# A change to a kernel

A Trainium2 kernel in raw Bass. Each change is traced through the code before it is run; then its result is given, and at the end why.

## The inputs

From the reference program:

~~~python
D_MODEL = 1024
BATCH = 1
SEQ = 256
DEPTH = 2
N_DENSE = (DEPTH + 1) // 2
N_MOE = DEPTH // 2
MLA_HEADS = 8
MLA_NOPE = 64
MLA_ROPE = 32
MLA_QK = MLA_NOPE + MLA_ROPE
MLA_V = 64
MLA_Q_RANK = D_MODEL // 4
MLA_KV_RANK = D_MODEL // 4
ROPE_BASE = 10000.0
Q_BLOCK = 128
GLA_HEADS = 4
GLA_DK = 64
GLA_DV = 128
GLA_GATE_RANK = 16
GLA_TAU = 16.0
GLA_CHUNK = 16
POOL_WINDOWS = (2, 4, 8, 16)
POOL_GROUP = 128
POOL_WIDTH = 4 * POOL_GROUP
N_BRANCH = 3
BRANCH_WIDTH = 512
D_FF = 2816
N_EXPERTS = 8
TOP_K = 2
D_EXPERT = 1408
EPS = 1e-6
IN_SPLITS = (MLA_Q_RANK, MLA_KV_RANK, MLA_ROPE,
             GLA_HEADS * GLA_DK, GLA_HEADS * GLA_DK, GLA_HEADS * GLA_DV, GLA_GATE_RANK, GLA_HEADS * GLA_DV,
             POOL_WIDTH, N_BRANCH * D_MODEL)
D_IN = sum(IN_SPLITS)
kernel_name = 'hybrid_mla_gla_pool_gated_moe'
_drawn_inputs = setup_inputs
def setup_inputs(seed: int = 0) -> dict:
    key = jax.random.key(seed)
    ks = jax.random.split(key, 32)
    f32 = jnp.float32
    def w(k, shape, fan_in):
        return jax.random.normal(k, shape, f32) * fan_in ** -0.5
    def gain(k, shape):
        return 1.0 + 0.05 * jax.random.normal(k, shape, f32)
    x = jax.random.normal(ks[0], (BATCH, SEQ, D_MODEL), f32)
    offset = jax.random.randint(ks[1], (BATCH, 1), 0, 1024, dtype=jnp.int32)
    positions = jnp.arange(SEQ, dtype=jnp.int32)[None, :] + offset
    return {
        'x': x,
        'positions': positions,
        'g_mix': gain(ks[2], (DEPTH, D_MODEL)),
        'w_in': w(ks[3], (DEPTH, D_MODEL, D_IN), D_MODEL),
        'g_cq': gain(ks[4], (DEPTH, MLA_Q_RANK)),
        'w_uq': w(ks[5], (DEPTH, MLA_Q_RANK, MLA_HEADS * MLA_QK), MLA_Q_RANK),
        'g_ckv': gain(ks[6], (DEPTH, MLA_KV_RANK)),
        'w_ukv': w(ks[7], (DEPTH, MLA_KV_RANK, MLA_HEADS * (MLA_NOPE + MLA_V)), MLA_KV_RANK),
        'g_qk_q': gain(ks[8], (DEPTH, MLA_QK)),
        'g_qk_k': gain(ks[9], (DEPTH, MLA_QK)),
        'w_gla_gate_up': w(ks[10], (DEPTH, GLA_GATE_RANK, GLA_HEADS * GLA_DK), GLA_GATE_RANK),
        'b_gla_gate': 0.1 * jax.random.normal(ks[11], (DEPTH, GLA_HEADS * GLA_DK), f32),
        'g_gla_out': gain(ks[12], (DEPTH, GLA_DV)),
        'w_pool': w(ks[13], (DEPTH, len(POOL_WINDOWS), POOL_GROUP, POOL_GROUP), POOL_GROUP),
        'pool_scale': gain(ks[14], (DEPTH, POOL_WIDTH)),
        'w_branch': w(ks[15], (DEPTH, N_BRANCH, BRANCH_WIDTH, D_MODEL), BRANCH_WIDTH),
        'w_out': w(ks[16], (DEPTH, D_MODEL, D_MODEL), D_MODEL),
        'g_ffn': gain(ks[17], (DEPTH, D_MODEL)),
        'w_ffn_gate': w(ks[18], (N_DENSE, D_MODEL, D_FF), D_MODEL),
        'w_ffn_up': w(ks[19], (N_DENSE, D_MODEL, D_FF), D_MODEL),
        'w_ffn_down': w(ks[20], (N_DENSE, D_FF, D_MODEL), D_FF),
        'w_router': w(ks[21], (N_MOE, D_MODEL, N_EXPERTS), D_MODEL),
        'w_exp_gate': w(ks[22], (N_MOE, N_EXPERTS, D_MODEL, D_EXPERT), D_MODEL),
        'w_exp_up': w(ks[23], (N_MOE, N_EXPERTS, D_MODEL, D_EXPERT), D_MODEL),
        'w_exp_down': w(ks[24], (N_MOE, N_EXPERTS, D_EXPERT, D_MODEL), D_EXPERT),
    }
def setup_inputs(seed=0):
    import zlib
    import numpy as np
    out = dict(_drawn_inputs(seed))
    spreads = {}
    factors = {'g_cq': 3.548, 'g_ckv': 2.795, 'g_qk_q': 4.46, 'g_qk_k': 4.525}
    for name, (base, spread) in spreads.items():
        noise = np.random.default_rng([zlib.crc32(name.encode()), seed]).standard_normal(out[name].shape)
        drawn = base * np.exp(spread * noise) if base else spread * noise
        out[name] = __import__('jax').numpy.asarray(drawn.astype(out[name].dtype))
    for name, factor in factors.items():
        out[name] = (out[name] * factor).astype(out[name].dtype)
    return out
~~~

## The kernel

This version passes the check below. Parts that the changes do not touch are left out, as marked.

~~~python
import concourse.bass as bass
from concourse import mybir
from contextlib import ExitStack
import numpy as np
D, T, DEPTH, P = 1024, 256, 2, 128
KD = D // P
TT = T // P
H, NOPE, ROPE, DV = 8, 64, 32, 64
QK = NOPE + ROPE
HALF = ROPE // 2
RANK = D // 4
KR = RANK // P
GH, GDK, GDV, GRANK, GC = 4, 64, 128, 16, 16
TAU = 16.0
LEVELS = 8
WINDOWS = (2, 4, 8, 16)
NG = len(WINDOWS)
NBR, BW = 3, 512
KB = BW // P
DFF, NE, DE = 2816, 8, 1408
# ... lines 21 to 35 left out
UNIT_LOADS = ["G0", "U0", "G1", "U1", "D0", "G2", "U2", "D1", "G3", "U3", "D2", "D3"]
NDENSE = DFF // UF
CAP = 96
# ... lines 39 to 90 left out
    bank, n = AUX[key]
    return bank, AUX_USES[bank] * r + n
SLOT, NSLOT = 3072, 4
# ... lines 94 to 96 left out
PARAMS = [("g_mix", DEPTH * KD), ("g_ffn", DEPTH * KD), ("g_cq", DEPTH * KR), ("g_ckv", DEPTH * KR),
          ("b_gla_gate", DEPTH * 2), ("g_gla_out", DEPTH), ("pool_scale", DEPTH * NG),
          ("g_qk_q", DEPTH), ("g_qk_k", DEPTH)]
PCOL, NPAR = {}, 0
for _n, _k in PARAMS:
    PCOL[_n] = NPAR
    NPAR += _k
LOADS = (["va", "vb", "cq", "ckv", "gq", "gk", "uq", "ukv", "oga", "ogb", "ua", "ub"]
# ... lines 105 to 108 left out
W_IN = {"va": (C_GV, 256), "vb": (C_GV + 256, 272), "cq": (C_Q, 256), "ckv": (C_KV, 288), "gq": (C_GQ, 256), "gk": (C_GK, 256),
# ... lines 110 to 114 left out
SPLIT_NO = {name: i for i, name in enumerate(SPLIT)}
READER = {**{x: x for x in W_IN}, "ckv": "ckv1", "ogb": "og1", "vb": "vb1", **{x: f"b{x[2]}{x[3]}1" for x in BRANCH_LOADS},
          "out2": "w01", "out3": "w11"}
HALF_K = {"oga": 0, "ogb": 1}
# ... lines 119 to 125 stand in the diff
    return [0, 0, mixer, NDENSE * per][segment]
def half_place(j):
    i = j // 2
    half = 0 if UNIT_LOADS[i][0] == "D" else j % 2
    same = [x for x in range(i % NSLOT, len(UNIT_LOADS), NSLOT) if half == 0 or UNIT_LOADS[x][0] != "D"]
    return half, len(same), same.index(i)
NB = 6
QUADS = [f"{a}{hf}" for a in range(TT) for hf in range(2)]
MIX_USES = (["hm00", "hm01", "va", "hm10", "hm11", "vb0", "vb1", "cq", "ckv0", "ckv1", "gq", "lt0", "lt1", "lr", "gk"]
# ... lines 135 to 143 left out
USES = [(L, u) for L in range(DEPTH) for u in MIX_USES]
# ... lines 145 to 147 left out
    for L, name in USES:
# ... lines 149 to 155 left out
def hybrid_trunk(nc, A, out):
# ... lines 157 to 159 left out
    ADD, SUB, MUL, MAX, MIN = ALU.add, ALU.subtract, ALU.mult, ALU.max, ALU.min
    ctx = ExitStack()
    with ctx:
        def sb(name, shape, dt=F32):
            return ctx.enter_context(nc.sbuf_tensor(name, shape, dt))
        def over(*wanted):
            with ExitStack() as tmp:
                return [tmp.enter_context(nc.sbuf_tensor(name, shape, dt)) for name, shape, dt in wanted]
        sems = {}
        def sem(name):
            if name not in sems:
                sems[name] = ctx.enter_context(nc.semaphore(name))
            return sems[name]
        ring = sb("ring", [P, NSLOT, SLOT])
        x_tok = sb("x_tok", [P, TT, D])
        hT, = over(("hT", [P, KD, T], F32))
        hTe, w_hi_last = over(("hTe", [P, TSLOTS, 2, KD, CAP], F32R), ("w_hi_last", [P, 1, SLOT // 2], F32R))
        h_hi = sb("h_hi", [P, KD, T], F32R)
        h_lo = sb("h_lo", [P, KD, T], F32R)
# ... lines 179 to 192 left out
        xn = big[:, 0:TT * D].rearrange("p (a d) -> p a d", a=TT)
        gain = big[:, TT * D:TT * D + D]
# ... lines 195 to 225 left out
        q = qk[0:QK, 0:2048].rearrange("p (h t) -> p h t", h=H)
        k = qk[0:QK, 2048:4096].rearrange("p (h t) -> p h t", h=H)
# ... lines 228 to 231 left out
        rns = sb("rns", [P, 2 * 2 * DEPTH + 2 * DEPTH])
# ... lines 233 to 237 left out
        ident = sb("ident", [P, P])
# ... lines 239 to 243 left out
        grope = sb("grope", [P, 2, DEPTH, ROPE])
        krt = sb("krt", [P, 2, TT, ROPE])
        invf = sb("invf", [P, HALF])
# ... lines 247 to 252 stand in the diff
        sloti = scr[:, PADW:PADW + CAP].bitcast(I32)
        attn = Pr[:, :, :].rearrange("p a j -> p (a j)")[:, 0:4 * T].rearrange("p (c x) -> p c x", c=2)
        attn_far = PT[:, :, :].rearrange("p a j -> p (a j)")[:, 0:2 * T].rearrange("p (c x) -> p c x", c=2)
# ... lines 256 to 263 left out
        def half_inv(L, a):
            x = 4 * DEPTH + 2 * L + a
            return rns[:, x:x + 1]
        def by_row(ap, n):
            return ap.unsqueeze(2).broadcast_to([P, TT, n])
        def every(ap, n):
            return ap.unsqueeze(1).broadcast_to([ap.shape[0], n, T])
# ... lines 271 to 287 left out
        wgu = rows3[0:GRANK, 0:DEPTH, :]
        posi = scr[:, 5 * T:5 * T + TT].bitcast(I32)
        posf = scr[:, 5 * T + TT:5 * T + 2 * TT]
        wr = sb("wr", [P, KD, NE])
# ... lines 292 to 300 left out
        PS = ctx.enter_context(nc.psum_tensor("PS", [P, 8, 512], F32))
# ... lines 302 to 305 left out
        def use(L, name):
            b, n = USE[(L, name)]
            return PS[:, b, :], sem(f"bank_full{b}"), sem(f"bank_free{b}"), n
# ... lines 309 to 315 left out
        def norm_block(w, a, c):
            return 4 * w + (a + 2 * c if w % 2 else 2 * a + c)
# ... lines 318 to 344 left out
        def round_hi(act, u, j, kind, n):
            b, uses = half_buffer(u, j)
            i = j // 2
            half, per, place = half_place(j)
            act.wait_ge(sem(f"half_full{i % NSLOT}{half}"), 16 * (per * n + per * NDENSE * kind + place + 1))
# ... lines 350 to 354 left out
        def rest_lo(dve, u, j):
# ... lines 356 to 359 left out
            dve.tensor_tensor(lo, ring[:, (j // 2) % NSLOT, w0:w0 + words], hi.bitcast(F32), SUB).then_inc(sem(f"lo_ready{b}"), 1)
# ... lines 361 to 377 left out
        def piece_done(eng, L, name, p):
# ... lines 379 to 385 left out
            elif last in GATE_LOADS:
# ... lines 387 to 392 left out
        def piece_of(L, name, p):
            n = PIECE_WORDS[name]
            s, _ = slot_of(L, name)
            return ring[:, s, p * n:(p + 1) * n], m_hi[:, p, 0:n], m_lo[:, p, 0:n]
        block = ctx.enter_context(nc.Block())
# ... lines 398 to 404 stand in the diff
            def mixer_read(L, name):
                if name in SPLIT:
                    sp.wait_ge(sem("m_lo_ready"), piece_no(L, name, PIECES - 1) + 1)
                    return
                _, full, _, n = use(L, LAST_USE[name])
                sp.wait_ge(full, n + 1)
            def unit_read(u, i):
                wait_lo(sp, u, 2 * i + 1)
            def mixer_load(L, name):
                s, _ = slot_of(L, name)
                i = LOADS.index(name)
                if i == NSLOT - 1 and L == 0:
                    sp.wait_ge(use(-1, "par")[1], 1)
                if i >= NSLOT:
                    mixer_read(L, LOADS[i - NSLOT])
                elif L > 0:
                    unit_read(dense_unit(NDENSE - 1), len(UNIT_LOADS) - NSLOT + i)
                def put(src, cols, first=0):
                    kk = src.shape[0] // P
                    dst = ring[:, s, first:first + kk * cols].rearrange("p (k c) -> p k c", k=kk)
                    sp.dma_start(dst, kp(src)).then_inc(sem(f"slot_full{s}"), 16)
# ... lines 426 to 433 stand in the diff
                    kh = HALF_K[name]
                    put(w_in[L, kh * 512:(kh + 1) * 512, c0:c0 + cn], cn)
                elif name in W_IN:
                    c0, cn = W_IN[name]
                    put(w_in[L, :, c0:c0 + cn], cn)
                elif name == "uq":
                    put(w_uq[L], H * QK)
                elif name == "ukv":
                    put(w_ukv[L], H * (NOPE + DV))
                elif name == "pool":
                    dst = ring[:, s, 0:NG * P].rearrange("p (g c) -> p g c", g=NG)
                    sp.dma_start(dst, A["w_pool"][L].rearrange("g p c -> p g c")).then_inc(sem(f"slot_full{s}"), 16)
                elif name[:2] == "br":
                    n, hf = int(name[2]), int(name[3])
                    put(A["w_branch"][L, n, :, hf * 512:(hf + 1) * 512], 512)
                elif name in GATE_LOADS:
                    j, kh = divmod(int(name[1:]), 2)
                    put(w_in[L, kh * 512:(kh + 1) * 512, C_G + j * 512:C_G + (j + 1) * 512], 512)
                else:
                    kh, c = divmod(int(name[3]), 2)
                    put(A["w_out"][L, kh * 512:(kh + 1) * 512, c * 512:(c + 1) * 512], 512)
            def unit_loads(kind, wg, wu, wd, x, uo):
                wg, wu, wd = wg[x], wu[x], wd[x]
                for i, name in enumerate(UNIT_LOADS):
                    s = i % NSLOT
                    g0, gn = GROUPS[int(name[1])]
                    words, _ = half_words(2 * i)
                    if i >= NSLOT:
                        unit_read((kind, uo), i - NSLOT)
                    elif isinstance(uo, int) and uo == 0:
                        mixer_read(kind, LOADS[max(x for x in range(NL) if x % NSLOT == i)])
                    else:
                        unit_read((kind, uo - 1), len(UNIT_LOADS) - NSLOT + i)
                    for half in range(2):
                        dst = ring[:, s, half * words:(half + 1) * words]
                        if name[0] == "D":
                            if half:
                                src = wd[g0 * P:(g0 + gn) * P, :].rearrange("(k p) c -> p k c", p=P)
                                dst = ring[:, s, 0:gn * D].rearrange("p (k c) -> p k c", k=gn)
                                sp.dma_start(dst, src).then_inc(sem(f"half_full{s}0"), 16)
                        else:
                            w = wg if name[0] == "G" else wu
                            rows = slice(half * D // 2, (half + 1) * D // 2)
                            src = w[rows, g0 * P:(g0 + gn) * P].rearrange("(k p) c -> p k c", p=P)
                            sp.dma_start(dst.rearrange("p (k c) -> p k c", k=KD // 2), src).then_inc(sem(f"half_full{s}{half}"), 16)
            for i, name in enumerate(LOADS):
# ... lines 480 to 485 stand in the diff
                          .then_inc(sem("pos_in"), 16)
                    for x, g in enumerate(("g_qk_q", "g_qk_k")):
                        for L in range(DEPTH):
                            sp.dma_start(grope[:, x, L, :], A[g][L:L + 1, NOPE:QK].broadcast_to([P, ROPE]))\
                              .then_inc(sem("grope_in"), 16)
            fg = A["w_ffn_gate"][0].rearrange("k (u c) -> u k c", c=UF)
            fu = A["w_ffn_up"][0].rearrange("k (u c) -> u k c", c=UF)
            fd = A["w_ffn_down"][0].rearrange("(u k) c -> u k c", k=UF)
            unit_loads(0, fg, fu, fd, 0, 0)
            with sp.Fori(1, NDENSE) as i:
# ... lines 496 to 498 left out
            eg, eu, ed = A["w_exp_gate"][0], A["w_exp_up"][0], A["w_exp_down"][0]
            unit_loads(1, eg, eu, ed, 0, 0)
            with sp.Fori(1, NE) as e:
                unit_loads(1, eg, eu, ed, e, e)
            sp.wait_ge(sem("passes_known"), 1)
            npass = sp.value_load(npi[0:1, 0:1], min_val=1, max_val=PASSES)
            with sp.If(npass > 1):
                with sp.Fori(1, npass) as r:
                    with sp.Fori(0, NE) as e:
                        unit_loads(1, eg, eu, ed, e, r * NE + e)
        @block.tensor
        def _(pe):
# ... lines 511 to 519 left out
            def wslot(s, kk, cols):
                return ring[:, s, 0:kk * cols].rearrange("p (k c) -> p k c", k=kk)
# ... lines 522 to 524 left out
            def turn_h(L, which, a, c):
                w = 2 * L + (which == "hf")
                bank, full = begin(L, f"{which}{a}{c}")
                if w == 2 * DEPTH - 1:
# ... lines 529 to 536 stand in the diff
            def spread(w):
                if w == 1:
                    pe.wait_ge(sem("gate_free0"), gate_no(1, 0))
                pe.wait_ge(sem("diag_ready"), w + 1)
                pe.matmul(PS[:, 6, 0:T], ones[:, :], rdiag, start=True, stop=True).then_inc(sem("rnb_full"), 1)
# ... lines 542 to 546 left out
            def by_pieces(L, name, groups, x_hi=h_hi, x_lo=h_lo, k0=0, total=KD, ahead={}, opening={}):
# ... lines 548 to 571 left out
            def token_after_token(L, name, dsts, fulls, x_hi=h_hi, x_lo=h_lo, k0=0, total=KD, between={}, source=None):
                cols = W_IN[name][1] if name in W_IN else 512
                per = PIECE_WORDS[name] // cols
                for a in range(TT):
                    for p in range(PIECES):
# ... lines 577 to 582 left out
                        for k in range(per):
# ... lines 584 to 586 left out
                            t = slice(a * P, (a + 1) * P)
# ... lines 588 to 601 left out
            def zeros(n, b):
                for _ in range(n):
                    pe.matmul(PS[:, b, :], zb[:, :], zb[:, :].unsqueeze(1).broadcast_to([P, 4, P]), start=True, stop=True,
                              skip_group_check=True)
            IDLE_BANK = USE[(-1, "par")][0]
# ... lines 607 to 614 stand in the diff
                if L == 0:
                    turn_h(L, "hm", 0, 0), turn_h(L, "hm", 0, 1)
                    zeros(MORE_ZEROS, IDLE_BANK)
                bank, full = begin(L, "va")
                token_after_token(L, "va", [bank[:, a * 256:(a + 1) * 256] for a in range(TT)], [None, full],
# ... lines 620 to 670 left out
                pe.wait_ge(sem("gu_in"), 16)
# ... lines 672 to 687 left out
                def gate(i, ahead={}):
# ... lines 689 to 691 left out
                    for a in range(TT):
                        groups.append((sem(f"gate_full{a}"), [(PS[:, 6 + a, :], 0, 512, a)]))
# ... lines 694 to 718 left out
                def near(v):
# ... lines 720 to 726 left out
                    for d in range(2):
                        for a in range(1 if v == LEVELS else TT):
                            for c, (bank, full) in enumerate(banks):
                                rows = slice(c * GDK, (c + 1) * GDK)
# ... lines 731 to 738 left out
                                else:
                                    o, half = (2 * d + a) * 64, P if v < LEVELS - 1 else 64
# ... lines 741 to 954 left out
            def first_gather(r, pair, tokens):
                e0, ne = BATCHES[0]
                n = ne * CAP
                for part, rows in enumerate((htok_hi, htok_lo)):
                    done = sem(("htok_hi_ready", "htok_lo_ready")[part])
                    for a in tokens:
                        pe.wait_ge(done, a + 1 if pair < KD // 4 else TT + a + 1)
# ... lines 962 to 968 left out
            def first_gathered(r, pairs):
                pe.wait_ge(sem("first_hi_copied"), KD // 2 * r + pairs)
                pe.wait_ge(sem("first_lo_copied"), KD // 2 * r + pairs)
# ... lines 972 to 1108 left out
        def _(pool):
            step = Chain(pool, sem("pool_step"))
            pool.memset(zb[:], 0.0).then_inc(sem("zeros_ready"), 1)
            pool.memset(ring[:, NSLOT - 1, 0:P], 0.0).then_inc(sem("rows_clear"), 1)
# ... lines 1113 to 1142 left out
            for L in range(DEPTH):
# ... lines 1144 to 1168 left out
                for g, w in enumerate(WINDOWS):
# ... lines 1170 to 1172 left out
                    pool.tensor_tensor(u[:, g, PADW:W], win[:, PADW:W], u[:, g, PADW:W], SUB).then_inc(sem("pooled"), 1)
# ... lines 1174 to 1184 left out
            for a in range(TT):
# ... lines 1186 to 1188 left out
                pool.dma_start(y[:, a, :], x_tok[:, a, :]).then_inc(sem("residual_out"), 16)
# ... lines 1190 to 1213 left out
            for r in range(1, PASSES):
                with pool.If(npass > r):
                    rows_added(r)
# ... lines 1217 to 1231 stand in the diff
                return bank, free
            def freed(L, name):
                _, _, free, n = use(L, name)
                act.wait_ge(free, n + 1)
            def pcol(name, i=0, rows=P):
                return par[0:rows, PCOL[name] + i:PCOL[name] + i + 1]
            def two(ap):
                return ap.rearrange("p (a t) -> p a t", a=2)
# ... lines 1240 to 1246 stand in the diff
                    piece_done(act, L, name, p)
                    raw, hi, _ = piece_of(L, name, p)
                    act.activation(hi, raw, ACT.Copy).then_inc(sem("m_hi_ready"), 1)
            FIRST, LAST = range(PIECES - 1), [PIECES - 1]
            def load_gain(w):
# ... lines 1252 to 1258 stand in the diff
            def roots(w):
                act.wait_ge(sem("squared"), 2 * w + 2)
                act.activation(inv_rms(w), ssn[:, :], ACT.Sqrt, bias=eps[:, 0:1], scale=1.0 / D).then_inc(sem("rn_ready"), 1)
            def high(w, a, c):
                bank, free = full(w // 2, f"{('hm', 'hf')[w % 2]}{a}{c}")
                x = bank.rearrange("p (k t) -> p k t", t=P)
# ... lines 1265 to 1275 stand in the diff
                act.activation(rnb[:, :], PS[:, 6, 0:T], ACT.Copy).then_inc(sem("rnb_set"), 1)
            def mixer(L):
                w = 2 * L
                if L:
# ... lines 1280 to 1286 stand in the diff
                    bank, free = full(-1, "par")
                    act.activation(par[:, :], bank[:, 0:NPAR], ACT.Copy).then_inc(free, 1)
                    freed(-1, "par")
                    c = PCOL["g_qk_q"]
                    act.activation(par[NOPE:QK, c:c + 2 * DEPTH], ones[NOPE:QK, 0:2 * DEPTH], ACT.Copy).then_inc(sem("gains_ready"), 1)
# ... lines 1292 to 1298 left out
                for a in range(TT):
                    act.activation(latsq[:, a, :], bank[:, a * RANK:(a + 1) * RANK], ACT.Square, scale=inv_rms(w, a),
# ... lines 1301 to 1303 left out
                for a in range(TT):
                    bank, _ = full(L, f"ckv{a}")
                    act.activation(latsq[:, 2 + a, :], bank[:, 0:RANK], ACT.Square, scale=inv_rms(w, a), accum_out=rl[:, 2 + a:3 + a])\
                       .then_inc(sem("latent_squares"), 1)
                act.wait_ge(sem("latent_squares"), 2 * L + 2)
                act.activation(rl[:, :], rl[:, :], ACT.Sqrt, bias=eps[:, 0:1], scale=1.0 / RANK).then_inc(sem("latent_roots"), 1)
                for a in range(TT):
# ... lines 1311 to 1313 left out
                    act.activation(krt[:, 0, a, :], bank[:, RANK:RANK + ROPE], ACT.Copy, scale=inv_rms(w, a)).then_inc(sem("kr_in"), 1)
                act.wait_ge(sem("latent_inverse"), L + 1)
                for a in range(TT):
                    bank, free = full(L, f"ckv{a}")
                    act.activation(latn[:, a, RANK:2 * RANK], bank[:, 0:RANK], ACT.Copy, scale=rl[:, 2 + a:3 + a]).then_inc(free, 1)
# ... lines 1319 to 1336 left out
                def out_gate(i):
# ... lines 1338 to 1340 left out
                    act.activation(th[:, :, :], two(bank), ACT.Tanh, scale=half_inv(L, i)).then_inc(sem("og_tanh"), 1)
# ... lines 1342 to 1354 left out
                act.activation(rk16[:, :], rk16[:, :], ACT.Sqrt, bias=eps[:, 0:1], scale=1.0 / QK).then_inc(sem("qk_roots"), 1)
# ... lines 1356 to 1363 left out
                for x in QUADS:
                    a, hf = int(x[0]), int(x[1])
                    bank, free = full(L, f"tq{x}")
                    act.activation(q[:, 4 * hf:4 * hf + 4, a * P:(a + 1) * P], bank[0:QK, :].rearrange("p (h t) -> p h t", h=4),
                                   ACT.Copy, scale=pcol("g_qk_q", L, QK)).then_inc(free, 1)
                act.wait_ge(sem("z_abs"), L + 1)
                act.activation(ztmp[:, 2:4, :], ztmp[:, 2:4, :], ACT.Exp, scale=-1.0).then_inc(sem("z_step"), 1)
# ... lines 1371 to 1405 left out
                def yt_high(a):
# ... lines 1407 to 1410 left out
                    act.activation(y_parts[1][0][:, :, a * P:(a + 1) * P], bank.rearrange("p (h t) -> p h t", t=P), ACT.Copy,
                                   scale=pcol("g_gla_out", L)).then_inc(sem("yt_hi_ready"), 1)
# ... lines 1413 to 1417 left out
                def exps(h):
                    for a in range(TT):
# ... lines 1420 to 1424 left out
                        ins = act.activation(Pr[:, h % 3, w], Pr[:, h % 3, w], ACT.Exp, bias=nbs[:, h % 2, a:a + 1],
                                             scale=-1.0, accum_out=sums[:, h % 2, a:a + 1])
                    ins.then_inc(sem("exp_done"), 1)
                def turned(h):
# ... lines 1429 to 1432 left out
                    act.activation(PT[:, h % 2, :], bank[:, 0:3 * P], ACT.Copy).then_inc(free, 1)
                def values(i):
                    bank, free = full(L, f"o{i}")
                    act.activation(ys[:, i, :], bank[:, 0:T], ACT.Copy).then_inc(free, 1)
                def pool_out(i):
                    bank, free = full(L, f"pl{i}")
                    for j in range(2):
                        ins = act.activation(ys[:, 2 * KB + 2 * i + j, :], bank[:, j * T:(j + 1) * T], ACT.Copy,
                                             scale=pcol("pool_scale", L * NG + 2 * i + j))
# ... lines 1442 to 1454 left out
                act.activation(rg[:, :, :], rg[:, :, :], ACT.Sqrt, bias=eps[:, 2:3], scale=4.0 / GDV).then_inc(sem("go_roots"), 1)
# ... lines 1456 to 1487 left out
            def dense(u, first=False):
                def gate_up(g):
# ... lines 1490 to 1494 left out
                    act.activation(hid_hi[:, g0:g0 + gn, :], hidf[:, 0:gn, :], ACT.Copy).then_inc(sem("hid_hi_ready"), 1)
# ... lines 1496 to 1515 left out
            def first_tokens(r, pair):
                e0, ne = BATCHES[0]
                act.wait_ge(sem("first_hi_full"), KD // 2 * r + pair + 1)
# ... lines 1519 to 1521 left out
            def rows_out(r, e, n):
# ... lines 1523 to 1532 left out
                act.activation(ye[0:CAP, e % 2, 0:512], PS[0:CAP, 6, :], ACT.Copy, scale=rw[0:CAP, e:e + 1]).then_inc(sem("first_ready"), 1)
            def expert(r, e, n):
                for j in range(HALVES + 1):
                    if j == ESPLIT - 1 and e > 0:
                        rows_out(r, e - 1, n - 1)
                    for what, g in high_after(e, j - ESPLIT):
                        if what == "gu":
# ... lines 1540 to 1545 left out
                            act.activation(sile[:, g % 2, 0:gn * P], PS[0:CAP, 2 * (g % 2), 0:gn * P], ACT.Silu,
                                           scale=rsl[0:CAP, e:e + 1])\
                               .then_inc(sem("sile_ready"), 1)
                        elif what == "tr":
# ... lines 1550 to 1552 left out
                            act.activation(hdT_hi[:, g0:g0 + gn, :], PS[:, 4 + b, 0:gn * CAP].rearrange("p (k c) -> p k c", k=gn),
                                           ACT.Copy).then_inc(sem("hdT_hi_ready"), 1)
# ... lines 1555 to 1558 left out
            def one_pass(r):
# ... lines 1560 to 1562 left out
                if isinstance(r, int):
# ... lines 1564 to 1567 left out
                    act.wait_ge(sem("rn_set"), 2 * DEPTH)
                    act.activation(rsp[:, :, 0], inv_rms(2 * DEPTH - 1), ACT.Copy).then_inc(sem("rsp_ready"), 1)
# ... lines 1570 to 1582 left out
        def _(dve):
# ... lines 1584 to 1630 left out
            def rope_factors():
                dve.wait_ge(sem("rope_tables"), 1)
                dve.wait_ge(sem("grope_in"), 16 * 2 * DEPTH)
                cos, sin = (cs[:, i, :].rearrange("p (a j) -> p a j", a=TT) for i in range(2))
                for L in range(DEPTH):
                    for x in range(2):
                        g = grope[:, x, L, :].rearrange("p (s j) -> p s j", s=2)
                        by_cos, by_sin = (ropes[:, L, x, i, :, :].rearrange("p a (s j) -> p a s j", s=2) for i in range(2))
                        for s in range(2):
                            gs, other = (g[:, i, :].unsqueeze(1).broadcast_to([P, TT, HALF]) for i in (s, 1 - s))
# ... lines 1641 to 1643 left out
            def latent_inverse(L):
# ... lines 1645 to 1647 left out
                dve.tensor_tensor(two_rl, two_rl, inv_rms(2 * L).unsqueeze(1).broadcast_to([P, 2, TT]), MUL)\
# ... lines 1649 to 1654 left out
            def turn_rope(x, tmp, by_cos, by_sin, last):
                for s in range(2):
                    ins = dve.tensor_tensor(tmp[..., s * HALF:(s + 1) * HALF], x[..., (1 - s) * HALF:(2 - s) * HALF],
                                            by_sin[..., s * HALF:(s + 1) * HALF], MUL)
                step(ins)
                step(dve.tensor_tensor(x, x, by_cos, MUL))
# ... lines 1661 to 1674 stand in the diff
                dve.wait_ge(sem("htok_hi_ready"), norm_block(0, 0, 0) + a + 2 * c + 1)
                dve.tensor_tensor(htok_lo[:, a, d], xn[:, a, d], htok_hi[:, a, d].bitcast(F32), SUB).then_inc(sem("htok_lo_ready"), 1)
            def inverse(w):
                dve.wait_ge(sem("rn_ready"), w + 1)
                ins = dve.reciprocal(inv_rms(w), inv_rms(w))
                if w % 2 == 0:
                    step(ins)
                    x = 4 * DEPTH + w
# ... lines 1683 to 1685 left out
            def diagonal(w):
                if w == 0:
                    dve.wait_ge(sem("inv_freq"), HALF)
                for a in range(TT):
                    ins = dve.tensor_scalar(rdiag[:, a * P:(a + 1) * P], ident[:, :], inv_rms(w, a), None, MUL)
                ins.then_inc(sem("diag_ready"), 1)
            def split(L, name, pieces=range(PIECES)):
                for p in pieces:
                    dve.wait_ge(sem("m_hi_ready"), piece_no(L, name, p) + 1)
                    raw, hi, lo = piece_of(L, name, p)
                    dve.tensor_tensor(lo, raw, hi.bitcast(F32), SUB).then_inc(sem("m_lo_ready"), 1)
            FIRST, LAST = range(PIECES - 1), [PIECES - 1]
            def mixer(L):
                w = 2 * L
                if L:
                    split(L, "va")
# ... lines 1702 to 1704 left out
                def x_dense(a, c):
                    x = x_tok[:, a, c * 512:(c + 1) * 512]
                    dve.scalar_tensor_tensor(x, PS[:, 4 + 2 * a + c, :], inv_rms(w - 1, a), x, MUL, ADD).then_inc(sem("x_dense"), 1)
                    dve.wait_ge(sem("x_dense"), 2 * a + c + 1)
# ... lines 1709 to 1722 stand in the diff
                v_half("va", 0)
                split(L, "cq", FIRST)
                for a in range(TT):
# ... lines 1726 to 1765 left out
                turn_rope(qt[:, :, :, NOPE:QK], qtmp, by_cos, by_sin, lambda ins: ins.then_inc(sem("q_turned"), 1))
# ... lines 1767 to 1770 left out
                dve.tensor_tensor(rk16.rearrange("p (a h) -> p a h", a=TT), rk16.rearrange("p (a h) -> p a h", a=TT),
                                  sskr.unsqueeze(2).broadcast_to([P, TT, H]), ADD).then_inc(sem("k_sums"), 1)
# ... lines 1773 to 1821 left out
                if L == 0:
                    dve.wait_ge(sem("gains_ready"), 1)
                    dve.wait_ge(sem("router_in"), 16)
# ... lines 1825 to 1827 left out
                for x in QUADS:
                    a, hf = int(x[0]), int(x[1])
                    bank, free = full(L, f"tk{x}")
                    dve.tensor_scalar(k[:, 4 * hf:4 * hf + 4, a * P:(a + 1) * P], bank[0:QK, :].rearrange("p (h t) -> p h t", h=4),
                                      pcol("g_qk_k", L, QK), None, MUL).then_inc(free, 1)
# ... lines 1833 to 1930 left out
                def yt_low(a):
# ... lines 1932 to 1934 left out
                    dve.scalar_tensor_tensor(lo, bank.rearrange("p (h t) -> p h t", t=P), pcol("g_gla_out", L),
                                             hi.bitcast(F32), MUL, SUB).then_inc(free, 1)
# ... lines 1937 to 1954 left out
                def merged_low(m):
# ... lines 1956 to 1959 left out
                    dve.tensor_tensor(mg_lo[y], bank.rearrange("p (k t) -> p k t", t=P), mg_hi[y].bitcast(F32), SUB).then_inc(free, 1)
# ... lines 1961 to 2020 left out
            def dense(u, first=False):
                def gate_up(g):
# ... lines 2023 to 2025 left out
                    def gate_scaled(t):
# ... lines 2027 to 2030 left out
                        dve.tensor_tensor(sil[:, t, :], PS[:, tile_bank(g0 + t), 0:T], rnb[:, :], MUL).then_inc(sem("gate_scaled"), 1)
# ... lines 2032 to 2080 left out
            def first_tokens(r, pair):
                e0, ne = BATCHES[0]
                dve.wait_ge(sem("first_lo_full"), KD // 2 * r + pair + 1)
# ... lines 2084 to 2105 left out
            def expert(r, e, n):
                for j in range(HALVES + 1):
# ... lines 2108 to 2113 left out
                    for what, g in rest_after(e, j - ESPLIT):
                        if what == "gu":
                            g0, gn = GROUPS[g]
                            dve.wait_ge(sem("sile_ready"), len(GROUPS) * n + g + 1)
                            dve.tensor_tensor(hide[:, g % 2, 0:gn * P], sile[:, g % 2, 0:gn * P],
                                              PS[0:CAP, 2 * (g % 2) + 1, 0:gn * P], MUL).then_inc(sem("hide_ready"), 1)
                        elif what == "tr":
# ... lines 2121 to 2123 left out
                            dve.tensor_tensor(hdT_lo[:, g0:g0 + gn, :],
                                              PS[:, 4 + b, 0:gn * CAP].rearrange("p (k c) -> p k c", k=gn),
                                              hdT_hi[:, g0:g0 + gn, :].bitcast(F32), SUB).then_inc(sem(f"aux_free{b}"), 1)
# ... lines 2127 to 2142 left out
            def most_rows():
                step(dve.tensor_tensor(rsm[:, 0:2], rt8[:, :, 1], rt8[:, :, 0], SUB))
                inverse(2 * DEPTH - 1)
                dve.tensor_tensor(rsm[:, 0:2], rsm[:, 0:2], inv_rms(2 * DEPTH - 1), MUL).then_inc(sem("logit_gap"), 1)
                dve.wait_ge(sem("rsp_ready"), 1)
                dve.tensor_tensor(rsp[:, :, 1], inv_rms(2 * DEPTH - 1), rsp[:, :, 0].bitcast(F32), SUB).then_inc(sem("rsp_ready"), 1)
            def weigh(r):
                free, every_pos = spare[:, 0, :, :], spare[:, 1, :, :]
                if isinstance(r, int):
# ... lines 2152 to 2161 left out
                    dve.tensor_tensor(wsel[:, :, :, 1], wt[:, :, :], wsel[:, :, :, 0].bitcast(F32), SUB).then_inc(sem("wsel_ready"), 1)
# ... lines 2163 to 2179 left out
            def one_pass(r):
# ... lines 2181 to 2194 left out
                dve.tensor_scalar(pos[:, :, :], pos[:, :, :], float(CAP), None, SUB).then_inc(sem("pos_step"), 1)
# ... lines 2196 to 2207 left out
        self.eng, self.sem, self.n = eng, sem, 0
# ... lines 2209 to 2232 left out
~~~

## The check

Each version is built for the chip and then run in the instruction-level simulator with its race detector on. The run must end, and the outputs must be finite and agree with the reference within bounds. A version can fail by a data race, a semaphore race, a deadlock, NaN or inf, wrong values, a read of memory that it has not written, or a refusal by the build. The simulator fills memory that was never written with NaN and refuses most reads of bytes that still belong to an earlier tile. The race detector takes semaphore waits and drains, with what follows from them, as order. Queue order serves between TensorE's matmuls and transposes, except in the row-tile case below; on another engine it does not order a compute instruction's write after an earlier compute instruction's read, whatever the distance. It also counts as data races, when nothing orders them, two engines on one PSUM bank and 32-partition quadrant, reads included; two matmuls from different row tiles of one tiling mode into one bank and quadrant; and two Pool instructions in which different Q7 cores both read or both write the same 16 partitions, the cores being counted from each operand's start partition. A wait on an engine's compute instruction covers its earlier compute instructions. Most reads of SBUF or PSUM bytes last written under another tensor's name are refused, padding included.

## Change 1, to the kernel above

~~~diff
--- before.py
+++ after.py
@@ -119,7 +119,7 @@
 PIECE_WORDS = {x: KD // (2 if x in HALF_K else 1) // PIECES * W_IN[x][1] if x in W_IN else 512 for x in SPLIT}
 OPEN = ["oga"] + [f"g{i}" for i in range(0, 12, 2)] + ["out0", "out1"]
 USED = [PIECES if x in OPEN else PIECES - 1 for x in SPLIT]
-FIRST_ZEROS, MORE_ZEROS = 13, 5
+FIRST_ZEROS, MORE_ZEROS = 7, 4
 assert len(UNIT_LOADS) % NSLOT == 0
 def filled(segment, s):
     mixer, per = len(range(s, NL, NSLOT)), len(UNIT_LOADS) // NSLOT
@@ -247,6 +247,7 @@
         cs = sb("cs", [P, 2, TT * HALF])
         lrt = cs[:, 0, :].rearrange("p (a r) -> p a r", a=TT)
         par = sb("par", [P, NPAR])
+        gfirst = sb("gfirst", [P, KD])
         eps = sb("eps", [P, 3])
         ang = scr[:, T:T + 4 * TT * HALF].rearrange("p (a t) -> p a t", a=4)
         cnt = scr[:, 0:PADW].bitcast(I32)
@@ -398,7 +399,7 @@
         @block.sync
         def _(sp):
             x_rows = A["x"].rearrange("b (a p) d -> p (b a) d", p=P)
-            sp.dma_start(x_tok[:, 0, :], x_rows[:, 0, :]).then_inc(sem("x_in0"), 16)
+            sp.dma_start(x_tok[:, 0, 0:512], x_rows[:, 0, 0:512]).then_inc(sem("x_in0"), 16)
             w_in, w_uq, w_ukv = A["w_in"], A["w_uq"], A["w_ukv"]
             def kp(ap):
                 return ap.rearrange("(k p) c -> p k c", p=P)
@@ -426,8 +427,11 @@
                 if name == "va" and L == 0:
                     c0, cn = W_IN[name]
                     half = KD // 2 * cn
-                    sp.dma_start(ring[:, s, 0:half].rearrange("p (k c) -> p k c", k=KD // 2), kp(w_in[L, 0:D // 2, c0:c0 + cn]))\
-                      .then_inc(sem("va_first"), 16)
+                    for p in range(2):
+                        sp.dma_start(ring[:, s, p * half // 2:(p + 1) * half // 2].rearrange("p (k c) -> p k c", k=KD // 4),
+                                     kp(w_in[L, p * D // 4:(p + 1) * D // 4, c0:c0 + cn])).then_inc(sem(f"va_piece{p}"), 16)
+                        if p == 0:
+                            sp.dma_start(x_tok[:, 0, 512:D], x_rows[:, 0, 512:D]).then_inc(sem("x_in0"), 16)
                     put(w_in[L, D // 2:D, c0:c0 + cn], cn, half)
                 elif name in HALF_K:
                     c0, cn = W_IN[name]
@@ -480,6 +484,14 @@
                 mixer_load(0, name)
                 if i == 0:
                     sp.dma_start(x_tok[:, 1, :], x_rows[:, 1, :]).then_inc(sem("x_in1"), 16)
+                if i == 1:
+                    for pname, n in PARAMS[1:]:
+                        r0 = PCOL[pname]
+                        wide = QK if pname in ("g_qk_q", "g_qk_k") else P
+                        src = A[pname] if wide == QK else A[pname].rearrange("l (k p) -> (l k) p", p=P)
+                        sp.dma_start(ring[r0:r0 + n, NSLOT - 1, 0:wide], src).then_inc(sem("params_in"), 16)
+                    sp.dma_start(wgu[:, :, :], A["w_gla_gate_up"].rearrange("l r c -> r l c")).then_inc(sem("gu_in"), 16)
+                    sp.dma_start(wr[:, :, :], A["w_router"][0].rearrange("(k p) e -> p k e", p=P)).then_inc(sem("router_in"), 16)
                 if i == 2:
                     for a in range(TT):
                         sp.dma_start(posi[:, a:a + 1], A["positions"][:, a * P:(a + 1) * P].rearrange("b p -> p b"))\
@@ -529,8 +541,12 @@
                     evacuated(L, f"w{c}{a}")
                     rows = x_tok
                 else:
-                    pe.wait_ge(sem("xn_ready"), norm_block(w, a, c) + 1)
-                    rows = xn
+                    if w:
+                        pe.wait_ge(sem("xn_ready"), norm_block(w, a, c) - 3)
+                        rows = xn
+                    else:
+                        pe.wait_ge(sem(f"x_in{a}"), 16 if a else 16 * (c + 1))
+                        rows = x_tok
                 for i in range(4):
                     mm = pe.transpose(bank[:, i * P:(i + 1) * P], rows[:, a, (4 * c + i) * P:(4 * c + i + 1) * P], ident[:, :])
                 mm.then_inc(full, 1)
@@ -607,8 +623,10 @@
             pe.wait_ge(sem("zeros_ready"), 1)
             zeros(FIRST_ZEROS, IDLE_BANK)
             pe.wait_ge(sem("ident_ready"), 1)
+            pe.wait_ge(sem("first_gain_in"), 16)
+            pe.transpose(PS[:, 6, 0:KD], ring[0:KD, NSLOT - 1, 0:P], ident[0:KD, 0:KD]).then_inc(sem("first_gain_full"), 1)
             def parameters():
-                pe.wait_ge(sem("params_in"), 16 * len(PARAMS))
+                pe.wait_ge(sem("params_in"), 16 * (len(PARAMS) - 1))
                 bank, full = begin(-1, "par")
                 pe.transpose(bank[:, 0:NPAR], ring[0:NPAR, NSLOT - 1, 0:P], ident[0:NPAR, 0:NPAR]).then_inc(full, 1)
             def mixer(L):
@@ -1217,15 +1235,10 @@
         @block.scalar
         def _(act):
             rows = ring[:, NSLOT - 1, 0:P]
-            act.dma_start(gain, A["g_mix"][0:1, :].broadcast_to([P, D])).then_inc(sem("gain_in"), 16)
             act.wait_ge(sem("rows_clear"), 1)
-            for name, n in PARAMS:
-                r0 = PCOL[name]
-                wide = QK if name in ("g_qk_q", "g_qk_k") else P
-                src = A[name] if wide == QK else A[name].rearrange("l (k p) -> (l k) p", p=P)
-                act.dma_start(rows[r0:r0 + n, 0:wide], src).then_inc(sem("params_in"), 16)
-            act.dma_start(wgu[:, :, :], A["w_gla_gate_up"].rearrange("l r c -> r l c")).then_inc(sem("gu_in"), 16)
-            act.dma_start(wr[:, :, :], A["w_router"][0].rearrange("(k p) e -> p k e", p=P)).then_inc(sem("router_in"), 16)
+            act.dma_start(rows[0:DEPTH * KD, :], A["g_mix"].rearrange("l (k p) -> (l k) p", p=P)).then_inc(sem("first_gain_in"), 16)
+            act.wait_ge(sem("first_gain_full"), 1)
+            act.activation(gfirst[:, :], PS[:, 6, 0:KD], ACT.Copy).then_inc(sem("first_gain"), 1)
             def full(L, name):
                 bank, f, free, n = use(L, name)
                 act.wait_ge(f, n + 1)
@@ -1240,7 +1253,7 @@
             def split(L, name, pieces=range(PIECES)):
                 s, r = slot_of(L, name)
                 if (L, name) == (0, "va") and max(pieces) < PIECES // 2:
-                    act.wait_ge(sem("va_first"), 16)
+                    act.wait_ge(sem(f"va_piece{max(pieces)}"), 16)
                 else:
                     act.wait_ge(sem(f"slot_full{s}"), 16 * r)
                 for p in pieces:
@@ -1252,7 +1265,7 @@
                 act.dma_start(gain, A[("g_mix", "g_ffn")[w % 2]][w // 2:w // 2 + 1, :].broadcast_to([P, D])).then_inc(sem("gain_in"), 16)
             def squared(w, a):
                 if w == 0:
-                    act.wait_ge(sem(f"x_in{a}"), 16)
+                    act.wait_ge(sem(f"x_in{a}"), 16 if a else 32)
                 if a:
                     act.wait_ge(sem("squared"), 2 * w + 1)
                 act.activation(squares, x_tok[:, a, :], ACT.Square, accum_out=ssn[:, a:a + 1]).then_inc(sem("squared"), 1)
@@ -1265,11 +1278,16 @@
                 k = slice(4 * c, 4 * c + 4)
                 if w == 2 * DEPTH - 1:
                     act.activation(hT[:, k, a * P:(a + 1) * P], x, ACT.Copy).then_inc(free, 1)
+                elif w == 0:
+                    for i in range(4):
+                        ins = act.activation(h_hi[:, 4 * c + i, a * P:(a + 1) * P], x[:, i, :], ACT.Copy,
+                                             scale=gfirst[:, 4 * c + i:4 * c + i + 1])
+                    ins.then_inc(sem("h_hi_ready"), 1)
                 else:
                     act.activation(h_hi[:, k, a * P:(a + 1) * P], x, ACT.Copy).then_inc(sem("h_hi_ready"), 1)
             def token_high(a, c):
                 d = slice(c * 512, (c + 1) * 512)
-                act.wait_ge(sem("xn_ready"), norm_block(2 * DEPTH - 1, a, c) + 1)
+                act.wait_ge(sem("xn_ready"), norm_block(2 * DEPTH - 1, a, c) - 3)
                 act.activation(htok_hi[:, a, d], xn[:, a, d], ACT.Copy).then_inc(sem("htok_hi_ready"), 1)
             def spread(w):
                 act.wait_ge(sem("rnb_full"), w + 1)
@@ -1280,7 +1298,8 @@
                     split(L, "va")
                     high(w, 0, 0), high(w, 0, 1)
                 else:
-                    high(w, 0, 0), split(L, "va", [0]), high(w, 0, 1), split(L, "va", [1]), split(L, "va", [2, 3])
+                    act.wait_ge(sem("first_gain"), 1)
+                    split(L, "va", [0]), high(w, 0, 0), split(L, "va", [1]), high(w, 0, 1), split(L, "va", [2, 3])
                 high(w, 1, 0), high(w, 1, 1)
                 split(L, "vb")
                 if L == 0:
@@ -1661,14 +1680,19 @@
                 last(dve.tensor_tensor(x, x, tmp, ADD))
             def gained(w, a, c):
                 d = slice(c * 512, (c + 1) * 512)
-                dve.wait_ge(sem("gain_in"), 16 * (w + 1))
-                if w == 0:
-                    dve.wait_ge(sem(f"x_in{a}"), 16)
+                dve.wait_ge(sem("gain_in"), 16 * w)
                 dve.tensor_tensor(xn[:, a, d], x_tok[:, a, d], gain[:, d], MUL).then_inc(sem("xn_ready"), 1)
             def low(w, a, c):
                 bank, free = full(w // 2, f"{('hm', 'hf')[w % 2]}{a}{c}")
                 y = (slice(None), slice(4 * c, 4 * c + 4), slice(a * P, (a + 1) * P))
                 dve.wait_ge(sem("h_hi_ready"), norm_block(w, a, c) + 1)
+                if w == 0:
+                    for k in range(4 * c, 4 * c + 4):
+                        t = slice(a * P, (a + 1) * P)
+                        ins = dve.scalar_tensor_tensor(h_lo[:, k, t], bank[:, (k - 4 * c) * P:(k - 4 * c + 1) * P], gfirst[:, k:k + 1],
+                                                       h_hi[:, k, t].bitcast(F32), MUL, SUB)
+                    ins.then_inc(free, 1)
+                    return
                 dve.tensor_tensor(h_lo[y], bank.rearrange("p (k t) -> p k t", t=P), h_hi[y].bitcast(F32), SUB).then_inc(free, 1)
             def token_low(a, c):
                 d = slice(c * 512, (c + 1) * 512)
@@ -1709,14 +1733,14 @@
                 if L:
                     dve.wait_ge(sem("down_full"), 1)
                     x_dense(0, 0), x_dense(0, 1)
-                gained(w, 0, 0), gained(w, 0, 1)
                 if L:
+                    gained(w, 0, 0), gained(w, 0, 1)
                     low(w, 0, 0), low(w, 0, 1)
                     wait_used(dve, dense_unit(NDENSE - 1), HALVES - 1)
                     x_dense(1, 0), gained(w, 1, 0), x_dense(1, 1), gained(w, 1, 1)
                 else:
-                    low(w, 0, 0), split(L, "va", [0]), low(w, 0, 1), split(L, "va", [1, 2])
-                    gained(w, 1, 0), split(L, "va", [3]), gained(w, 1, 1)
+                    dve.wait_ge(sem("first_gain"), 1)
+                    split(L, "va", [0]), low(w, 0, 0), split(L, "va", [1]), low(w, 0, 1), split(L, "va", [2, 3])
                 low(w, 1, 0), low(w, 1, 1)
                 split(L, "vb")
                 inverse(w), diagonal(w)
~~~

### Trace

1. The hunks, in order.
 - `FIRST_ZEROS, MORE_ZEROS` become 7 and 4: the number of filler matmuls into `IDLE_BANK`.
 - New `gfirst` [128, 8] F32, 32 bytes per partition.
 - SP: the first DMA loads only columns 0:512 of `x_tok[:, 0]` and adds 16 to `x_in0`.
 - SP: the first half of `va` becomes two DMAs, on `va_piece0` and `va_piece1`, with columns 512:1024 of `x_tok[:, 0]` between them, also on `x_in0`.
 - SP, at `i == 1`: eight parameter DMAs into ring slot 3, plus `wgu` and `wr`, all moved from the ACT queue.
 - PE: `turn_h` for w = 0 transposes `x_tok` instead of `xn`; the `xn_ready` counts drop by 4.
 - PE: a transpose of `ring[0:8, 3, 0:128]` into bank 6; `params_in` is awaited at 16*8.
 - ACT: the `gain` load and parameter DMAs are removed; one `g_mix` DMA, a wait and a copy into `gfirst` are added.
 - ACT: `va_piece` waits, `x_in0` at 32, a scaled `high` for w = 0, an adjusted `token_high`, a new order in `mixer`.
 - DVE: `gained` no longer runs for w = 0; `low` multiplies by `gfirst`; a new order in `mixer`.

2. Zeros and space. The counts only change how many times one idle bank is overwritten with zero by PE, in queue order. `gfirst` adds 32 bytes. `IDLE_BANK` comes from the `USE` table, and `NB = 6` puts that table in banks 0 to 5, so bank 6 is not the idle bank.

3. First gain transpose. The input is 8 rows by 128 columns, the identity is 8 by 8, and the output is `PS[:, 6, 0:8]` on 128 partitions: legal shapes, F32 throughout. `PCOL["g_mix"]` is 0 and `"l (k p) -> (l k) p"` puts layer 0 in rows 0..7, so column k of `gfirst` is block k of the layer 0 gain. The ACT DMA of rows 0:16 follows `act.wait_ge(sem("rows_clear"), 1)`, and PE waits for `first_gain_in` 16. Is bank 6 touched early by another engine? The next printed use is `spread(0)`, behind `diag_ready`; DVE gives that after its wait on `first_gain`, which ACT increments when it has read bank 6. This closes.

4. Parameter DMAs on SP. What orders them against the clearing of the same rows? Pool writes `pool.memset(ring[:, NSLOT - 1, 0:P], 0.0).then_inc(sem("rows_clear"), 1)`: slot 3, words 0..127, all 128 partitions. The moved DMA writes `ring[r0:r0 + n, NSLOT - 1, 0:wide]`. With `PARAMS[1:]`, `g_ffn` has r0 = 16 and n = 16, so rows 16..31 and words 0..127; `g_cq` takes rows 32..35; the last, `g_qk_k`, takes two rows and 96 words. Every one lies inside the memset.
 The old block stood below `act.wait_ge(sem("rows_clear"), 1)` on ACT. That wait stayed on ACT, while the DMAs went to SP.

5. SP's waits up to `i == 1`, traced. The block starts with the `x_tok` DMA. For i = 0, `mixer_load(0, "va")` has neither `i == NSLOT - 1` (3) nor `i >= NSLOT` (4), and L is 0, so it emits no wait; it issues `va_piece0`, the second x half, `va_piece1` and the `put`. Then comes `x_in1`. For i = 1, `mixer_load(0, "vb")` passes the same tests, again without a wait. Then the parameter loop begins, with no `wait_ge` in it. The only early SP wait, `sp.wait_ge(use(-1, "par")[1], 1)`, comes at i = 3, after these DMAs.
 Does another semaphore carry `rows_clear` to SP? PE gets it through `first_gain_in`, and ACT has it directly, but SP has awaited neither. Eight DMA writes and a Pool memset therefore touch the same bytes with nothing ordering them. If the memset happened to be late it would also erase gains; in any timing it is an unordered write against a write. The printed lines around the hunk are complete here, so no left-out wait intervenes.

6. `x_in0`. Two DMAs add 16 each: columns 0:512, then columns 512:1024, with only a `va` DMA between them and no SP wait. PE waits `16 if a else 16 * (c + 1)`, so block (0, 0) goes at 16. Can the 16 be met by a mixture? The Trainium skill's DMA page says that each engine adds its 1 as it finishes, that completion is not FIFO per issuing engine, and that two DMAs in flight on one semaphore can satisfy an intermediate wait before the first has landed. So 16 can consist of, say, 12 from the first and 4 from the second. The wait for 32, in `squared` and for c = 1, is sound, but the wait for 16 is not: a semaphore race, and with it a possible read of `x_tok` columns that have not arrived.

7. `va_piece`. `half` is 4*256 = 1024 words; each p covers 512 words, two k-blocks, rows p*256..p*256+255 of `w_in`. `max(pieces)` is 0 then 1 for ACT's calls `[0]` and `[1]`, each with its own semaphore; `[2, 3]` takes `slot_full0`, to which only the `put` adds. This closes.

8. Counts of `xn_ready`. Four increments of w = 0 are gone, so `norm_block(w, a, c) + 1` becomes `- 3`. For w = 1, the first block has norm_block 4 and waits for 1; for w = 3, the first has 12 and waits for 9. `gain_in` at 16*w fits with w = 0's load gone: `load_gain(1)` provides 16. The callers of `load_gain` and any wait they make are left out.

9. `high` and `low` for w = 0. ACT copies 128 columns at a time, with `gfirst[:, k]` as a per-partition scale; the PSUM column block i is feature block 4c + i with features on partitions, so the gain is the right one. DVE awaits `h_hi_ready` at norm_block + 1 and computes bank*gain - h_hi, one PSUM tensor input and one from SBUF, then increments `free` once per block on the last of four instructions, as before. DVE awaits `first_gain` before its first read of `gfirst`, and ACT awaits its own copy. `ident` is awaited before the PE work. These close.

10. The par transpose. PE reads rows 0:NPAR; rows 0..15 were awaited through `first_gain_in` and the remainder through `params_in` at 128, exactly eight DMAs of 16. The first-gain transpose reads partitions 0..7 and the SP DMAs write partitions from 16 up, so those two do not overlap.

11. Weighing. Two faults stand. The race of step 5 holds on every schedule and involves the earliest instructions: the SP parameter DMAs are issued without waiting on anybody, while PE reaches its `x_in0` wait only after the `g_mix` DMA has completed and the gain transpose has been issued. The shared `x_in0` of step 6 comes second. The forecast is a data race between Pool's memset of slot 3 and the parameter DMAs on SP.

Verdict before the run: it fails with a data race (chance of passing: 3 in 100).

### Result

The version failed with a semaphore race.

~~~text
SemaphoreRace: PE (I-577) waits for semaphore $100 x_in0 >= 16, which can be met by SP (I-52) (incremented it to 16) and also by SP (I-54) (incremented it to 32): on hardware the wait may pass after either.
~~~

## Trying a fix

Step 6 of the trace found this fault. The message's SP (I-52) and SP (I-54) fit the DMAs of columns 0:512 and 512:D, both on x_in0, and PE (I-577) the wait for 16. Step 5's missing rows_clear wait on SP is a second fault, mended here too.

~~~diff
--- before.py
+++ after.py
@@ -432,5 +432,5 @@
                                      kp(w_in[L, p * D // 4:(p + 1) * D // 4, c0:c0 + cn])).then_inc(sem(f"va_piece{p}"), 16)
                         if p == 0:
-                            sp.dma_start(x_tok[:, 0, 512:D], x_rows[:, 0, 512:D]).then_inc(sem("x_in0"), 16)
+                            sp.dma_start(x_tok[:, 0, 512:D], x_rows[:, 0, 512:D]).then_inc(sem("x_in0_far"), 16)
                     put(w_in[L, D // 2:D, c0:c0 + cn], cn, half)
                 elif name in HALF_K:
@@ -486,4 +486,5 @@
                     sp.dma_start(x_tok[:, 1, :], x_rows[:, 1, :]).then_inc(sem("x_in1"), 16)
                 if i == 1:
+                    sp.wait_ge(sem("rows_clear"), 1)
                     for pname, n in PARAMS[1:]:
                         r0 = PCOL[pname]
@@ -546,5 +547,5 @@
                         rows = xn
                     else:
-                        pe.wait_ge(sem(f"x_in{a}"), 16 if a else 16 * (c + 1))
+                        pe.wait_ge(sem("x_in0_far" if a == 0 and c else f"x_in{a}"), 16)
                         rows = x_tok
                 for i in range(4):
@@ -1266,5 +1267,7 @@
             def squared(w, a):
                 if w == 0:
-                    act.wait_ge(sem(f"x_in{a}"), 16 if a else 32)
+                    act.wait_ge(sem(f"x_in{a}"), 16)
+                    if a == 0:
+                        act.wait_ge(sem("x_in0_far"), 16)
                 if a:
                     act.wait_ge(sem("squared"), 2 * w + 1)
~~~

Each half of x_tok[:, 0] now has its own semaphore, so every 16 has one producer, and squared awaits both halves. The rows_clear wait orders the memset before the eight parameter DMAs; Pool increments it near its start without waiting on SP, so no cycle arises. One more semaphore is used. The remaining risk lies in left-out lines: a wait on xn_ready, gain_in or x_in0 with an old count, or an overlay that the removed w = 0 work used to order. Chance of passing: 77 in 100.

The patched version passed the check.

The run confirms that the patched version passes the check, which reports neither a race nor a deadlock; it was not run on a chip. The patch cures the reported fault: each wait for 16 now has one load behind it, and both halves stay separate. It costs one more semaphore, and the SP loads that follow the load of `vb` now stand behind Pool's memset. No run tested the `rows_clear` wait alone. The forecast's risk from left-out waits was a guess.

## Why change 1 failed

The deciding rule is the check's: with two DMAs in flight on one semaphore, an increment that a wait did not count must be ordered after the wait or after the increments it counted. The Trainium skill's DMA page gives the reason: increments of two DMAs in flight can mix on one semaphore, and an intermediate value does not tell which bytes have landed. The second half's increments were neither. Before the change one DMA filled the whole of `x_tok[:, 0]`, so 16 had one meaning. On a chip PE could transpose columns that have not landed.

The second fault's rule: a wait orders only the engine whose queue holds it, and what follows from that engine. ACT's wait on `rows_clear` protected the parameter loads only while they were issued from ACT.

The trace in hindsight. Step 6 had the reported cause, with the right lines and the right rule. Step 11 ranked it second and forecast a data race, saying of the step 5 race that it "holds on every schedule and involves the earliest instructions". What was not checked is that step 6 is equally certain: both loads are issued with no wait between and PE's 16 is fixed, so it too holds on every schedule. Step 11 set PE's late wait against the early issue of the parameter loads. But those loads stand at `i == 1`, after both loads of `x_tok[:, 0]`, which are SP's first and third DMAs. Which fault the checker prints first is not settled by the printed code; treating issue position as decisive was the assumption.

The memset race of steps 4 and 5 follows from the failing code, though no run reported it. The patched version puts a wait for `rows_clear` on SP, so it lacks that fault.

To carry over. When one load is split into two DMAs in flight on the same semaphore, check each wait below the full total: it is safe only where the increments that it does not count are ordered after the wait or after those that it counts. When DMAs move to another queue, check that the waits above them moved too, or that the new queue has the same order by another path.
